# A change to a kernel

A Trainium2 kernel in raw Bass. Each change is traced through the code before it is run; then its result is given, and at the end why.

## The inputs

From the reference program:

~~~python
D_MODEL = 1024
BATCH = 1
SEQ = 256
DEPTH = 2
D_CONV_A = 512
CONV_A_WIDTH = 3
D_CONV_B = 512
CONV_B_WIDTH = 31
N_HEADS = 16
HEAD_DIM = 64
D_ATTN = N_HEADS * HEAD_DIM
BLOCK_Q = 128
N_GROUPS = 4
EXPERTS_PER_GROUP = 8
N_EXPERTS = N_GROUPS * EXPERTS_PER_GROUP
TOP_K = 2
D_EXPERT = 512
ROW_CHUNK = 256
LN_EPS = 1e-5
DEEPNORM_ALPHA = (2 * DEPTH) ** 0.25
DEEPNORM_BETA = (8 * DEPTH) ** -0.25
N_EVEN = (DEPTH + 1) // 2
N_ODD = DEPTH // 2
D_IN_EVEN = 3 * D_CONV_A + 2 * D_CONV_B
D_MIX_EVEN = D_CONV_A + D_CONV_B
RMS_EPS = 1e-6
ROPE_THETA = 500000.0
SSD_HEAD_DIM = 64
SSD_D_INNER = D_MODEL
SSD_HEADS = SSD_D_INNER // SSD_HEAD_DIM
SSD_GROUPS = 4
SSD_D_STATE = 128
SSD_CONV = 4
SSD_CHUNK = 256
SSD_CONV_DIM = SSD_D_INNER + 2 * SSD_GROUPS * SSD_D_STATE
DIL_PAIRS = ((128, 1), (512, 4), (2048, 16))
DIL_HEAD_DIM = 64
DIL_HEADS_PER_GROUP = 8
DIL_HEADS = DIL_HEADS_PER_GROUP * len(DIL_PAIRS)
DIL_QKV = DIL_HEADS * DIL_HEAD_DIM
MOBA_HEAD_DIM = 64
def setup_inputs(seed=0):
    out = dict(first_inputs(seed))
    for name, value in second_inputs(seed + 1).items():
        if name != "x":
            out[name + "_2"] = value
    return out
def setup_inputs(seed=0):
    import zlib
    import numpy as np
    out = dict(_drawn_inputs(seed))
    spreads = {}
    factors = {'even_conv_b_bias': 3.97,
     'even_norm_b_b': 7.411,
     'router_group_b': 8.0,
     'router_expert_b': 6.291,
     'even_conv_b_2': 6.188,
     'even_q_norm_2': 8.0,
     'even_k_norm_2': 8.0,
     'odd_norm_w_2': 5.751,
     'odd_q_norm_2': 8.0,
     'odd_k_norm_2': 8.0}
    for name, (base, spread) in spreads.items():
        noise = np.random.default_rng([zlib.crc32(name.encode()), seed]).standard_normal(out[name].shape)
        drawn = base * np.exp(spread * noise) if base else spread * noise
        out[name] = jnp.asarray(drawn.astype(out[name].dtype))
    for name, factor in factors.items():
        out[name] = (out[name] * factor).astype(out[name].dtype)
    return out
~~~

## The kernel

This version passes the check below. Parts that the changes do not touch are left out, as marked.

~~~python
from contextlib import ExitStack
import numpy as np
import concourse.bass as bass
from concourse import mybir
F32 = mybir.dt.float32
I32 = mybir.dt.int32
ALU = mybir.AluOpType
ACT = mybir.ActivationFunctionType
AX = mybir.AxisListType.X
P = 128
TOK = 256
D = 1024
KT = D // P
# ... lines 14 to 52 left out
TURNS = ["x0", "x1", "x2", "x3", "h4", "qk0", "qk1", "qk2", "h5", "qk3", "qk4"]
# ... lines 54 to 63 left out
SSD_TABLES = [
    ("upto", P), ("ssd_add", HEAD_COLS), ("att_add", 4 * HEAD_COLS), ("cos", 16), ("sin", 16),
    ("dt_w", KT * 16), ("conv2_w", 64), ("conv2_b", 16), ("norm4", 8), ("norm5", 8),
# ... lines 67 to 113 left out
def build(nc, a, out, first=0, last=5):
    on = range(first, last + 1)
    turns = [n for n in TURNS if int({"x": n[1:], "h": n[1:], "q": "4" if n in
             ("qk0", "qk1", "qk2") else "5"}[n[0]]) in on]
    turn = {n: k for k, n in enumerate(turns)}
# ... lines 119 to 143 left out
    with ctx:
# ... lines 145 to 147 left out
        def sem(name):
            if name not in sems:
                sems[name] = ctx.enter_context(nc.semaphore(name))
            return sems[name]
        ring = sb("ring", RING * SLOT_WORDS)
        con = sb("tables_sb", EARLY + SLOT_WORDS)
# ... lines 154 to 159 left out
        def bank(b):
            return ps[:, b, :]
        def C(name):
            return con[:, CONST[name][0]:CONST[name][1]]
# ... lines 164 to 173 left out
        xT = xT_w.rearrange("p (k t) -> p k t", k=KT)
# ... lines 175 to 211 left out
        moved_T = sem("moved_T")
# ... lines 213 to 488 left out
        def _(pool):
            step = Steps(pool, "pool_step")
            def rotate(grp, gains):
                mul = ALU.mult
                for w in range(2):
# ... lines 494 to 521 left out
                    pool.sem_inc(sem("at_qk"), 1)
# ... lines 523 to 534 left out
                        pool.wait_ge(sem("late_in"), 16 * ((first == CONV) + (first < STICK) + 1))
# ... lines 536 to 542 left out
        def _(pe):
            def transposes(name, src, ready=lambda t, kk: None, tiles=(0, 1), at=range(4)):
                for b in [2 * t + kk for t in tiles for kk in range(2)]:
                    t, kk = b // 2, b % 2
                    ready(t, kk)
                    for j in range(4):
                        k = 4 * kk + j
                        ins = pe.transpose(bank(at[b])[:, j * P:(j + 1) * P],
                                           src[:, t, k * P:(k + 1) * P], ident)
                    ins.then_inc(transposed, 1)
            def wait_T(name, n=4):
                pe.wait_ge(moved_T, 4 * turn[name] + n)
# ... lines 555 to 561 left out
            def channels(g, b0):
                arrive(pe, g)
                w = slot8[slot(g)]
                for m in range(4):
                    o = ps[:, b0 + m // 2, (m % 2) * TOK:(m % 2 + 1) * TOK]
                    for k in range(KT):
                        ins = pe.matmul(o, w[:, k, m * P:(m + 1) * P], xT[:, k, :],
                                        start=(k == 0), stop=(k == KT - 1))
                ins.then_inc(chunk_done, 1)
            def tokens(g, b0):
                arrive(pe, g)
                w = slot8[slot(g)]
                for t in range(2):
                    for k in range(KT):
                        ins = pe.matmul(bank(b0 + t), xT[:, k, t * P:(t + 1) * P], w[:, k, :],
# ... lines 577 to 582 left out
            def residual(t, n):
                pe.matmul(bank(2 * t + n), C("alpha"), x[:, t, n * 512:(n + 1) * 512],
                          start=True, stop=False, skip_group_check=True)
            def output_tile(g0, n_chunks, mixT, c, t, parts=(0, 1)):
# ... lines 587 to 589 left out
                for n in parts:
                    for k in range(4):
                        ins = pe.matmul(bank(2 * t + n), mixT[:, 4 * c + k, t * P:(t + 1) * P],
# ... lines 593 to 606 left out
            def conv_mixers():
                g = base[CONV]
                pe.wait_ge(sem("padded"), 1)
                for _ in range(4):
                    pe.matmul(ps[:, 7, 0:TOK], xT[:, 0, 0:P], xT[:, 0, :], start=True, stop=True,
# ... lines 612 to 616 left out
                for k0, k1 in PIECES:
                    if k0:
                        pe.wait_ge(sem("piece_in" if k1 < KT else "late_in"), 16)
                    for m in range(4):
                        for k in range(k0, k1):
                            ins = pe.matmul(ps[:, m, 0:TOK], w[:, k, m * P:(m + 1) * P],
                                            xT[:, k, :], start=(k == 0), stop=(k == KT - 1),
# ... lines 624 to 650 left out
            def moe_round(tag, rnd, chunk, arrived, peeled, place, closing=None):
# ... lines 652 to 670 left out
                def quad(i, chunk_at, opening=False, closing=None):
# ... lines 672 to 712 left out
                    def put_back(t, n):
                        return pe.matmul(bank(2 * t + n), back[:, t * P:(t + 1) * P],
# ... lines 715 to 785 left out
            def experts(stage, layer):
                no, name = layer_no(stage), f"x{stage}"
                rw = C("router_w").rearrange("p (l k n) -> p l k n", l=2, k=KT)
                def router(t):
                    for k in range(KT):
# ... lines 791 to 796 left out
                        ins = pe.matmul(ps[:, 6, t * 36:(t + 1) * 36],
                                        xT[:, k, t * P:(t + 1) * P], rw[:, layer, k, :],
# ... lines 799 to 856 left out
                with pe.If(n > SLOTS):
                    pe.sem_inc(sem(f"m{layer}_more_chunk"), 1)
# ... lines 859 to 868 left out
            def stick_breaking():
# ... lines 870 to 877 left out
                def quarter(c, q):
# ... lines 879 to 882 left out
                    if c < 5:
                        for k in range(KT):
                            ins = pe.matmul(ps[:, 6 + q // 2, (q % 2) * TOK:(q % 2 + 1) * TOK],
                                            w[:, k, q * P:(q + 1) * P], xT[:, k, :],
                                            start=(k == 0), stop=(k == KT - 1))
                    else:
                        t = q // 2
                        for k in range(4 * (q % 2), 4 * (q % 2) + 4):
                            ins = pe.matmul(bank(6 + t), xT[:, k, t * P:(t + 1) * P], w[:, k, :],
# ... lines 892 to 894 left out
                def out(t, k):
# ... lines 896 to 903 left out
                    for n in range(2):
                        ins = pe.matmul(bank(STICK_OUT[t] + n), sk_mixT[:, k, t * P:(t + 1) * P],
# ... lines 906 to 925 left out
                        pe.wait_ge(sem("late_in"), 16 * ((first == CONV) + 1))
# ... lines 927 to 963 left out
                for t in range(2):
                    for k in range(KT):
                        ins = pe.matmul(bank(4 + t), xT[:, k, t * P:(t + 1) * P], w[:, k, :],
# ... lines 967 to 1023 left out
            def half(kind, g, part, b, ks=range(KT)):
# ... lines 1025 to 1031 left out
                if kind == "gate":
# ... lines 1033 to 1035 left out
                    for m in ms:
                        for k in range(KT):
                            ins = pe.matmul(ps[:, b + part, (m % 2) * TOK:(m % 2 + 1) * TOK],
                                            w[:, k, m * P:(m + 1) * P], xT[:, k, :],
                                            start=(k == 0), stop=(k == KT - 1))
                else:
                    for k in ks:
                        ins = pe.matmul(bank(b + part), xT[:, k, part * P:(part + 1) * P],
# ... lines 1044 to 1046 left out
            def seven(g, n):
# ... lines 1048 to 1064 left out
                x1, x2 = xT[:, :, 0:P], xT[:, :, P:TOK]
# ... lines 1066 to 1175 left out
            def ssd_dilated():
# ... lines 1177 to 1181 left out
                transposes("h4", at_h, ready, (0,))
                transposes("h4", at_h, ready, (1,))
                wait_T("h4")
# ... lines 1185 to 1188 left out
                    pe.wait_ge(sem("late_in"), 16 * ((first == CONV) + (first < STICK) + 1))
                for t in range(2):
                    for k in range(KT):
                        ins = pe.matmul(ps[:, 0, t * 16:(t + 1) * 16], xT[:, k, t * P:(t + 1) * P],
# ... lines 1193 to 1210 left out
                def turn_x(u):
# ... lines 1212 to 1214 left out
                    for j in range(4):
                        ins = pe.transpose(bank(2 + u % 2)[:, j * P:(j + 1) * P],
# ... lines 1217 to 1279 left out
                        some(shares.pop(0))
                    if 2 <= n < SSD_HEADS // 2:
                        square_sums(n - 2)
                    if n >= 1:
                        y(n - 1)
                    if n in (0, 2, 4, SSD_HEADS // 2):
                        some(shares.pop(0))
                square_sums(SSD_HEADS // 2 - 2)
                square_sums(SSD_HEADS // 2 - 1)
                attention(0, [(kind, g + 9 + n) for n, kind in enumerate("qkv")], opening=True)
                attention(1, [(kind, g + 12 + n) for n, kind in enumerate("qkv")])
                def early(c):
                    pe.wait_ge(sem("at_proj"), projected[0])
                    pe.wait_ge(sem("ss_y"), 2)
                    output_tile(g + 16, 3, mixT12, c, 0)
                attention(2, [("gate", g + 15)], [lambda: early(0), lambda: early(1)])
                output_tile(g + 16, 3, mixT12, 0, 1)
                pe.wait_ge(sem("at_weighed"), 2)
                pe.wait_ge(sem("at_o_moved"), 6)
                pe.wait_ge(sem("at_pT_moved"), 24)
                weights_T(0, 4)
                weights_T(1, 6)
                output_tile(g + 16, 3, mixT12, 1, 1, parts=(0,))
                pe.wait_ge(sem("at_wT_used"), 1)
                weights_T(2, 4)
                output_tile(g + 16, 3, mixT12, 1, 1, parts=(1,))
                pe.wait_ge(sem("at_mixT"), 1)
                output(g + 16, 3, mixT12, 2)
            def block_attention():
                g = base[MOBA]
                def ready(t, kk):
                    pe.wait_ge(sem(f"h_ready{t}"), (2 if SSD in on else 0) + kk + 1)
                transposes("h5", at_h, ready, (0,))
# ... lines 1313 to 1319 stand in the diff
                for part in range(2):
                    half("gate", g + 3, part, 6)
                no = 1 if SSD in on else 0
                attention(g_no(3), [(kind, g + 4 + n) for n, kind in enumerate("qkv")],
                          opening=True)
                def first_weights():
                    pe.wait_ge(sem("at_weighed"), 2 * no + 1)
                    pe.wait_ge(sem("at_proj"), projected[0])
                    weights_T(0, 0)
                def gate(m):
                    if m == 0:
                        pe.wait_ge(sem("at_wT_used"), spreads[0])
                    half("gate", g + 7, m // 2, 0, range(2, KT) if m % 2 else range(0, 2))
                def early():
                    pe.wait_ge(sem("at_proj"), projected[0])
                    pe.wait_ge(sem("at_mixT"), no + 1)
                    output_tile(g + 8, 2, mixT12, 0, 0)
                attention(g_no(4), [], turned=first_weights,
                          fills=[lambda: gate(0), lambda: gate(1), lambda: gate(2),
                                 lambda: gate(3), early])
                output_tile(g + 8, 2, mixT12, 0, 1, parts=(0,))
                pe.wait_ge(sem("at_weighed"), 2 * no + 2)
                pe.wait_ge(sem("at_pT_moved"), 8 * (g_no(4) + 1))
                weights_T(1, 4)
                output_tile(g + 8, 2, mixT12, 0, 1, parts=(1,))
                pe.wait_ge(sem("at_mixT"), no + 2)
                output(g + 8, 2, mixT12, 1)
            if first != CONV:
                pe.wait_ge(const_in, 32)
            run = {CONV: conv_mixers, MOE0: lambda: experts(MOE0, 0), STICK: stick_breaking,
                   MOE1: lambda: experts(MOE1, 1), SSD: ssd_dilated, MOBA: block_attention}
            for stage in on:
                run[stage]()
        @block.scalar
        def _(act):
# ... lines 1355 to 1360 left out
            def move_T(name, dst, scale=1.0, banks=None, order=range(4), moved=moved_T,
                       at=range(4)):
                for b in banks or (0, 1):
                    act.wait_ge(transposed, 4 * turn[name] + order.index(b) + 1)
                    kk = b % 2
                    act.activation(dst[:, 4 * kk:4 * kk + 4, (b // 2) * P:(b // 2 + 1) * P],
                                   bank(at[b]).rearrange("p (k c) -> p k c", k=4), ACT.Copy,
                                   scale=scale).then_inc(moved, 1)
            def done(g):
                act.wait_ge(chunk_done, g + 1)
            def root(n, at=0):
# ... lines 1372 to 1374 left out
                step.run(act.activation(y, root_w[:, at:at + n], ACT.Ln, scale=-2.0))
                act.activation(y, y, ACT.Exp, scale=-0.5).then_inc(sem("norm_act"), 1)
            def two_banks(b):
                return ps[:, b:b + 2, :]
            def conv_mixers():
                g = base[CONV]
                move_T("x0", xT, banks=(0, 2))
                for c in range(2):
                    done(g + c)
                    src = bank(6).rearrange("p (m t) -> p m t", m=2) if c else ps[:, 0:2, 0:TOK]
# ... lines 1385 to 1390 left out
                for m in (2, 3):
                    act.activation(cv_g[:, m, :], cv_gpad[:, m, 0:TOK], ACT.Identity,
                                   bias=C("conv_bb")[:, m:m + 1], scale=taps[:, m, 0:1])\
                        .then_inc(sem("cv_act_out"), 1)
                done(g + 2)
                act.activation(cv_a.rearrange("p (b m) t -> p b (m t)", b=2), two_banks(4),
                               ACT.Copy).then_inc(sem("cv_act_out"), 1)
                taps = C("conv_a").rearrange("p (m k) -> p m k", m=4)
                act.wait_ge(sem("cv_stages"), 1)
                for m in range(4):
                    act.activation(cv_y[:, m, :], cv_apad[:, m, 0:TOK], ACT.Copy,
                                   scale=taps[:, m, 0:1]).then_inc(sem("cv_act_out"), 1)
# ... lines 1403 to 1406 left out
                for m in range(4):
                    act.activation(cv_mixT[:, 4 + m, :], cv_g[:, m, :], ACT.Silu,
                                   bias=C("norm_b")[:, m:m + 1], scale=C("norm_g")[:, m:m + 1])\
# ... lines 1410 to 1414 left out
            def moe_round(tag, rnd, chunk, first_chunk):
# ... lines 1416 to 1420 left out
                def move_xg(count, ks=slice(4, 8), words=slice(0, 512)):
                    act.wait_ge(s("gathered"), count)
                    act.activation(xg[:, ks, :],
                                   ps[:, 7, words].rearrange("p (k s) -> p k s", s=P),
                                   ACT.Copy).then_inc(s("xg_high"), 1)
# ... lines 1426 to 1429 left out
                def quad(i, closing=False):
                    def move_hidden(e):
                        act.wait_ge(s("turning"), i * QUAD + (n2 * QUAD + e + 1))
                        act.activation(hidT[:, e, :], ps[:, 4 + e % 2, 0:P],
                                       ACT.Copy).then_inc(s("hidden_turned"), 1)
# ... lines 1435 to 1441 left out
                    act.activation(back, ps[:, 4, 0:TOK], ACT.Copy).then_inc(s("back_moved"), 1)
# ... lines 1443 to 1445 left out
                    if closing:
                        act.wait_ge(sem("ln_rows"), 2 * rnd + 1)
                        act.activation(lnr[:, 0, :].rearrange("p (n c) -> p n c", n=2),
                                       two_banks(4), ACT.Copy).then_inc(sem("ln_gain_moved"), 1)
# ... lines 1450 to 1452 left out
                    act.activation(yg[:, 0:512], bank(6), ACT.Copy).then_inc(s("yg_moved"), 1)
# ... lines 1454 to 1457 left out
            def experts(stage, layer):
                move_T(f"x{stage}", xT, banks=(0, 1))
                if stage != first:
                    root(1, 1)
                move_T(f"x{stage}", xT, banks=(2,), moved=sem("router_fed"))
                act.wait_ge(sem("router_fed"), layer_no(stage))
                act.sem_inc(moved_T, 1)
# ... lines 1465 to 1480 left out
            def stick_breaking():
                g = base[STICK]
                if turned_raw:
                    for t in range(2):
                        roots[0] += 1
                        act.wait_ge(sem("norm_dve"), roots[0])
                        act.activation(x[:, t, 512:], bank(2 * t + 1), ACT.Identity,
                                       bias=shift[:, t, 0:1], scale=rstd[:, t, 0:1])\
                            .then_inc(sem("norm_act"), 1)
                    cols = C("ffn_cols")
                    for b in (0, 2):
                        act.wait_ge(transposed, 4 * turn["x2"] + b + 1)
                        for k in range(4):
                            ins = act.activation(
                                xT[:, k, (b // 2) * P:(b // 2 + 1) * P],
                                bank(b)[:, k * P:(k + 1) * P], ACT.Identity,
                                bias=cols[:, KT + k:KT + k + 1], scale=cols[:, k:k + 1])
                        ins.then_inc(moved_T, 1)
                else:
                    move_T("x2", xT)
                def take(c):
# ... lines 1502 to 1504 left out
                    if kind == 2:
                        ins = act.activation(sk_v[:, :, half * 512:(half + 1) * 512],
                                             two_banks(b), ACT.Copy)
                    else:
                        m = KT * kind + 4 * half
                        ins = act.activation(
                            sk_qk[:, m:m + 4].rearrange("p (b m) t -> p b (m t)", b=2),
                            two_banks(b), ACT.Copy, scale=1.0 if kind else 0.125)
                    ins.then_inc(sem("sk_taken"), 1)
                def log_part(pr):
                    act.wait_ge(sem("sk_az"), pr + 1)
                    step.run(act.activation(sk_l[:, pr % 2], sk_l[:, pr % 2], ACT.Exp,
                                            scale=-1.0))
# ... lines 1518 to 1523 left out
                for n in range(SB_PAIRS):
# ... lines 1525 to 1537 left out
                    act.activation(sk_mixT[:, n, :], ps[:, 3, c:c + TOK], ACT.Copy)\
# ... lines 1539 to 1546 left out
            def keep(g, n):
# ... lines 1548 to 1551 left out
                act.activation(kept[n], ps[:, b + (n == 1), 0:TOK], ACT.Copy)\
# ... lines 1553 to 1562 left out
            def head_root(grp, kind):
# ... lines 1564 to 1566 left out
                act.activation(head_y[:, w], head_y[:, w], ACT.Exp, scale=-0.5)\
                    .then_inc(sem("head_y"), 1)
            def attention(grp, out_g, ahead, between=lambda pr: None, late=False):
                if grp in (0, g_no(3)):
                    move_T(qk_turn(grp), at_qkT, gain_of(grp, 0), (0, 2), at=qk_banks(grp))
                else:
                    move_T(qk_turn(grp), at_qkT, gain_of(grp, 0), (2, 0), (2, 3, 0, 1), at=qk_banks(grp))
# ... lines 1574 to 1586 left out
                def move_pT(pr):
# ... lines 1588 to 1591 left out
                    act.activation(at_pT[:, 0, :], ps[:, 4, 0:HEAD_COLS], ACT.Copy)\
# ... lines 1593 to 1609 left out
                if grp != g_no(3):
                    keep(q, 1)
                exps(0)
                if grp == g_no(3):
                    keep(q, 1)
                keep(q, 2)
                move_pT(0)
                between(0)
                exps(1)
                move_pT(1)
                between(1)
                squared(grp + 1, "q")
                keep(k, 0)
                exps(2)
                keep(k, 1)
                head_root(grp + 1, "q")
                keep(k, 2)
                move_pT(2)
                exps(3)
                squared(grp + 1, "k")
                move_pT(3)
                keep(v, 0)
                head_root(grp + 1, "k")
                keep(v, 1)
                keep(v, 2)
            def spread(grp):
                act.activation(at_wx[grp % 2].rearrange("p t (h d) -> p (t h) d", d=64),
                               at_wt[:, grp].rearrange("p t h -> p (t h)").unsqueeze(2)
                               .broadcast_to([P, 16, 64]), ACT.Copy).then_inc(sem("at_wx"), 1)
            def rms(stage):
                for t in range(2):
                    wait_x(act, stage, (t,))
# ... lines 1642 to 1650 stand in the diff
                    act.wait_ge(sem("ss_a"), 1)
                    step.run(act.activation(dt_v[2], dt_v[1], ACT.Exp, scale=-1.0))
                    act.activation(dt_v[3], dt_v[2], ACT.Ln, bias=ones[:, 0:1])\
                        .then_inc(sem("ss_soft"), 1)
                    act.activation(dt_v[4][:, 0, :], C("a_log"), ACT.Exp).then_inc(sem("ss_soft"), 1)
                w, b = C("conv2_w").rearrange("p (m k) -> p m k", k=4), C("conv2_b")
                for c in range(4):
                    if c == 2:
                        soft_dt()
                    done(g + c)
                    for m in range(4):
                        src = ps[:, 4 + 2 * (c % 2) + m // 2, (m % 2) * TOK:(m % 2 + 1) * TOK]
                        k = 4 * c + m
                        if c >= 2 and m == 0:
                            act.wait_ge(sem("ss_conv"), 4 * (c - 1))
                        act.activation(ss_pad[:, c % 2, m, 3:3 + TOK], src, ACT.Copy)\
                            .then_inc(sem("ss_taken"), 1)
                        act.activation(xa[:, k, :], src, ACT.Identity, bias=b[:, k:k + 1],
                                       scale=w[:, k, 3:4]).then_inc(sem("ss_taken"), 1)
                silu_table()
                for m in range(16):
                    act.wait_ge(sem("ss_conv"), m + 1)
                    act.activation(xa[:, m, :], xa[:, m, :], ACT.Silu).then_inc(sem("ss_silu"), 1)
                for c in range(2):
                    done(g + 4 + c)
                    act.activation(ss_z[:, 4 * c:4 * c + 4, :]
                                   .rearrange("p (b m) t -> p b (m t)", b=2), two_banks(4 + 2 * c),
                                   ACT.Silu).then_inc(sem("ss_z"), 1)
                roots_table()
                for q, b in enumerate(SSD_BANKS):
                    act.wait_ge(sem("ss_bc"), q + 1)
                    act.activation(ss_cb[:, q, :], ps[:, b, 0:HEAD_COLS], ACT.Copy)\
                        .then_inc(sem("ss_cb"), 1)
                def square(pr):
# ... lines 1685 to 1692 left out
                        act.activation(ss_arg[:, h % 2, :], ss_arg[:, h % 2, :], ACT.Exp)\
                            .then_inc(sem("ss_e"), 1)
                    c = g + 6 + n // 2
                    if n in (0, 2, 4):
                        keep(c, 0)
                        keep(c, 1)
                    if n in (2, 4):
                        squared(0, "qk"[(n - 2) // 2])
                    if n >= 1:
                        square(n - 1)
                    if n in (0, 2, 4):
                        keep(c, 2)
                    if n in (3, 5):
                        head_root(0, "qk"[(n - 3) // 2])
                square(SSD_HEADS // 2 - 1)
                def between(pr):
                    if pr == 0:
                        roots[0] += 1
                        act.wait_ge(sem("norm_dve"), roots[0])
                        step.run(act.activation(ss_root[1], ss_root[0], ACT.Ln, scale=-2.0))
                        act.activation(ss_root[1], ss_root[1], ACT.Exp, scale=-0.5)\
                            .then_inc(sem("norm_act"), 1)
                attention(0, 0, [(kind, g + 9 + n) for n, kind in enumerate("qkv")], between)
                attention(1, 1, [(kind, g + 12 + n) for n, kind in enumerate("qkv")])
                attention(2, 2, [("gate4", g + 15)])
                roots_table()
                act.wait_ge(sem("at_weighed"), 1)
                act.activation(at_em, at_em, ACT.Exp).then_inc(sem("at_em_exp"), 1)
                act.wait_ge(sem("at_weighed"), 2)
                spread(0)
                spread(1)
                act.wait_ge(sem("at_wT"), 1)
                spread(2)
# ... lines 1726 to 1731 stand in the diff
                squared(n, "q")
                keep(g + 1, 0)
                keep(g + 1, 1)
                head_root(n, "q")
                keep(g + 1, 2)
                squared(n, "k")
                keep(g + 2, 0)
                keep(g + 2, 1)
                head_root(n, "k")
                keep(g + 2, 2)
                take("gate5", g + 3, 6)
                roots_table()
                attention(n, 0, [(kind, g + 4 + c) for c, kind in enumerate("qkv")])
                no = 1 if SSD in on else 0
                act.wait_ge(sem("at_weighed"), 2 * no + 1)
                spread(0)
                attention(n + 1, 1, [("gate6", g + 7)], late=True)
                act.wait_ge(sem("at_weighed"), 2 * no + 2)
                spread(1)
            if first != CONV:
                act.wait_ge(const_in, 32)
            run = {CONV: conv_mixers, MOE0: lambda: experts(MOE0, 0), STICK: stick_breaking,
                   MOE1: lambda: experts(MOE1, 1), SSD: ssd_dilated, MOBA: block_attention}
            for stage in on:
                run[stage]()
        @block.vector
        def _(dve):
            step = Steps(dve, "dve_step")
            mul, add, sub, eq = ALU.mult, ALU.add, ALU.subtract, ALU.is_equal
            roots = [0]
            def two_banks(b):
                return ps[:, b:b + 2, :]
            def move_T(name, dst, banks=(2, 3), column=None, order=range(4), at=range(4),
                       gain=None):
                for b in banks:
                    kk = b % 2
                    dve.wait_ge(transposed, 4 * turn[name] + order.index(b) + 1)
                    o = dst[:, 4 * kk:4 * kk + 4, (b // 2) * P:(b // 2 + 1) * P]
                    i = bank(at[b]).rearrange("p (k c) -> p k c", k=4)
                    if gain is not None:
                        ins = dve.tensor_scalar(o, i, gain, 0.125, mul, mul)
                    elif column is None:
                        ins = dve.tensor_copy(o, i)
                    else:
                        f = column[:, 4 * kk:4 * kk + 4].unsqueeze(2).broadcast_to([P, 4, P])
                        ins = dve.tensor_tensor(o, i, f, mul)
                    ins.then_inc(moved_T, 1)
# ... lines 1779 to 1784 left out
            def root_begin(o, i, scale, eps, at=0):
                v, y, w = root_parts(o, at)
                dve.tensor_scalar(v, i, -0.5 * scale, -0.5 * eps, mul, add)\
# ... lines 1788 to 1800 left out
            def inv_root(o, i, scale, eps):
                root_end(o, root_begin(o, i, scale, eps))
# ... lines 1803 to 1807 left out
            def half_statistics(at, t, n):
                step.add(dve.bn_stats(stats[:, t, n, :], bank(at[t] + n)))
            def layer_norm(stage, before_last=lambda: None):
# ... lines 1811 to 1835 left out
                def scaled(t):
# ... lines 1837 to 1841 left out
                    for n in range(2):
                        part = x[:, t, n * 512:(n + 1) * 512]
                        bias = lnr[:, 1, n * 512:(n + 1) * 512] if mixer else bank(6 + n)
# ... lines 1845 to 1849 left out
                if stage == MOE0 and turned_raw:
                    arrived(1)
                    statistics(1)
                    for t in range(2):
# ... lines 1854 to 1857 left out
                        dve.tensor_scalar(x[:, t, 0:512], bank(2 * t), mv[:, t, 0:1],
# ... lines 1859 to 1887 left out
            def conv_mixers():
                g = base[CONV]
                dve.memset(xT[:, 0, :], 0.0).then_inc(sem("padded"), 1)
                step.add(dve.memset(cv_gpad[:, :, 0:CONV_B - 1], 0.0))
                step.add(dve.memset(cv_apad[:, :, 0:CONV_A - 1], 0.0))
                move_T("x0", xT, banks=(1, 3))
                sig = cv_sig.rearrange("p (m t) -> p m t", m=4)
                def gated(c):
                    dve.wait_ge(chunk_done, g + c + 1)
                    dve.wait_ge(sem("cv_act_out"), c + 1)
                    src = bank(7).rearrange("p (m t) -> p m t", m=2) if c else ps[:, 2:4, 0:TOK]
# ... lines 1899 to 1917 left out
                dve.sem_inc(sem("cv_stages"), 1)
# ... lines 1919 to 1942 left out
            def moe_round(tag, rnd, chunk, first_chunk, weigh=None):
# ... lines 1944 to 1961 left out
                def quad(i, closing=False):
# ... lines 1963 to 1984 left out
                    dve.tensor_copy(yg[:, 512:], bank(7)).then_inc(s("yg_moved"), 1)
# ... lines 1986 to 1989 left out
            def experts(stage, layer):
                no = layer_no(stage)
                dve.memset(rankm[:, :, 32:], 0.0).then_inc(sem("padded"), 1)
                move_T(f"x{stage}", xT, banks=(3,))
# ... lines 1994 to 2065 left out
                with dve.If(n > SLOTS):
# ... lines 2067 to 2079 left out
                    for t in range(2):
                        dve.bn_stats(stats[:, t, 0, :], bank(2 * t))\
# ... lines 2082 to 2087 left out
            def stick_breaking():
                g = base[STICK]
                if turned_raw:
                    cols = C("ffn_cols")
                    for b in (1, 3):
                        dve.wait_ge(transposed, 4 * turn["x2"] + b + 1)
                        for k in range(4, 8):
                            ins = dve.tensor_scalar(
                                xT[:, k, (b // 2) * P:(b // 2 + 1) * P],
                                bank(b)[:, (k - 4) * P:(k - 3) * P], cols[:, k:k + 1],
                                cols[:, KT + k:KT + k + 1], mul, add)
                        ins.then_inc(moved_T, 1)
# ... lines 2100 to 2108 left out
                else:
                    move_T("x2", xT)
# ... lines 2111 to 2144 left out
                    dve.wait_ge(sem("late_in"), 16 * ((first == CONV) + 1))
# ... lines 2146 to 2149 left out
                    if n + 1 < SB_PAIRS:
                        masked(n + 1)
                    logs(n)
                    if n + 1 < SB_PAIRS:
                        magnitude(n + 1)
                        soft(n + 1)
                    if n == 5:
                        add_residual(STICK, 1, STICK_OUT[1])
                    elif n == 6:
                        dve.wait_ge(chunk_done, g + 7)
                        add_residual(STICK, 0, STICK_OUT[0])
                layer_norm(STICK)
            rms_begun = {}
            def rms_begin(no, t):
                dve.wait_ge(sem("h_sq"), 2 * (no - 1) + t + 1)
                rms_begun[no, t] = root_begin(rms_r[:, t], mv[:, t, 0:1], 1.0 / D, RMS_EPS, 2 + t)
            def rms_norm(no, t):
                root_end(rms_r[:, t], rms_begun[no, t], 2 + t)
                for n in range(2):
                    c = slice(n * 512, (n + 1) * 512)
                    dve.tensor_scalar(at_h[:, t, c], x[:, t, c], rms_r[:, t, 0:1], None, mul)\
                        .then_inc(sem(f"h_ready{t}"), 1)
            def mean_squares(grp, kind):
                w = int(kind == "k")
                dve.wait_ge(sem("at_sq"), 2 * grp + w + 1)
                if grp:
                    dve.wait_ge(sem("at_qk"), 2 * (grp - 1) + w + 1)
                step.run(dve.tensor_reduce(head_w[:, w].rearrange("p t h -> p (t h)"),
                                           sq_words(grp).rearrange("p (h d) -> p h d", d=64),
                                           AX, add))
                dve.tensor_scalar(head_v[:, w], head_w[:, w], 1.0 / 64, RMS_EPS, mul, add)\
                    .then_inc(sem("head_v"), 1)
            def x_sums(name):
                low, high = slice(0, 4), slice(4, 8)
                x1, x2 = xT[:, :, 0:P], xT[:, :, P:TOK]
                n0 = 13 if name == "h5" and SSD in on else 0
                dve.wait_ge(moved_T, 4 * turn[name] + 4)
                for n, (a_, b_, op) in enumerate(((x2[:, low], x2[:, high], add),
                                                  (x_sum[0], x1[:, low], sub),
                                                  (x1[:, high], x_sum[1], sub),
                                                  (x1[:, low], x2[:, low], sub))):
                    if n in (1, 2):
                        dve.wait_ge(sem("added"), n0 + n)
                    dve.tensor_tensor(x_sum[n], a_, b_, op).then_inc(sem("added"), 1)
            summed = [0]
            def w_sums(upto):
                for n in range(summed[0], min(upto, 4 * len(sevens))):
                    summed[0] = n + 1
                    c, q = divmod(n, 4)
                    w = slot8[slot(sevens[c])]
                    if q == 0:
                        arrive(dve, sevens[c])
                    if n >= W_SUMS:
                        c6, q6 = divmod(n - W_SUMS, 4)
                        if q6 == 3:
                            dve.wait_ge(chunk_done, sevens[c6] + 1)
                        else:
                            dve.wait_ge(sem("product"), 6 * c6 + FREED_AT[q6])
                    if q in (1, 3):
                        dve.wait_ge(sem("w_sums"), n if q == 1 else n - 1)
                    w11, w12, w21, w22 = (w[:, 4 * a_:4 * a_ + 4, TOK * b_:TOK * b_ + TOK]
                                          for a_ in range(2) for b_ in range(2))
                    a_, b_ = ((w12, w11), (w22, w_sum[(n - 1) % W_SUMS]), (w22, w12),
                              (w21, w_sum[(n - 2) % W_SUMS]))[q]
                    dve.tensor_tensor(w_sum[n % W_SUMS], a_, b_, sub).then_inc(sem("w_sums"), 1)
            def corner(g):
                c, b = seven_no[g], seven_bank(g)
                o11, o22, cross, kind, grp = seven_out(g)
                dve.wait_ge(sem("product"), 6 * c + 5)
                dve.wait_ge(sem("kept"), 3 * c + 2)
                dve.tensor_tensor(kept[1], kept[1], ps[:, b + 1, TOK:], add)\
                    .then_inc(sem("added"), 1)
                if kind == 2 and grp:
# ... lines 2223 to 2230 left out
            def crossed(g):
# ... lines 2232 to 2234 left out
                dve.tensor_tensor(seven_out(g)[2], kept[2].unsqueeze(1).broadcast_to([P, 2, TOK]),
                                  bank(b + 1).rearrange("p (n c) -> p n c", n=2), add)\
                    .then_inc(sem("at_proj"), 1)
            def attention(grp, out_g, mask, g_ahead=None, between=lambda pr: None,
                          last=lambda: None, turned=lambda: None):
                if grp in (0, g_no(3)):
                    move_T(qk_turn(grp), at_qkT, (1, 3), at=qk_banks(grp), gain=gain_of(grp, 1))
                else:
                    move_T(qk_turn(grp), at_qkT, (3, 1), order=(2, 3, 0, 1), at=qk_banks(grp),
# ... lines 2244 to 2267 left out
                def move_o(b):
                    dve.wait_ge(sem("at_mixed"), 4 * grp + 2 * b + 2)
                    dve.tensor_copy(at_oT[:, out_g, 2 * b:2 * b + 2, :],
                                    bank(6 + b).rearrange("p (k t) -> p k t", k=2))\
# ... lines 2272 to 2299 left out
                move_pT(0)
                masked(1)
                corner(q)
                w_ahead(10)
                front(q)
                crossed(q)
                move_pT(1)
                between(1)
                masked(2)
                w_ahead(13)
                mean_squares(grp + 1, "q")
                move_pT(2)
                between(2)
                masked(3)
                w_ahead(16)
                corner(k)
                front(k)
                crossed(k)
                move_o(0)
                mean_squares(grp + 1, "k")
                move_pT(3)
                between(3)
                last()
                move_o(1)
                corner(v)
                front(v)
                crossed(v)
            def ssd_dilated():
                g = base[SSD]
                if MOE1 not in on:
                    rms_begin(1, 0)
                rms_norm(1, 0)
                rms_begin(1, 1)
# ... lines 2333 to 2339 stand in the diff
                d = dt_v
                def steps():
                    dve.wait_ge(sem("ss_dt"), 1)
                    step.run(dve.tensor_tensor(
                        d[0], ps[:, 0, 0:32].rearrange("p (t h) -> p t h", t=2),
                        C("dt_b").unsqueeze(1).broadcast_to([P, 2, 16]), add))
                    dve.scalar_tensor_tensor(d[1], d[0], -1.0, d[0], mul, ALU.max)\
                        .then_inc(sem("ss_a"), 1)
                    dve.wait_ge(sem("ss_soft"), 2)
                    step.run(dve.scalar_tensor_tensor(d[6], d[0], 0.0, d[3], ALU.max, add))
                    dve.scalar_tensor_tensor(d[5], d[6], -1.0,
                                             d[4][:, 0:1, :].broadcast_to([P, 2, 16]), mul, mul)\
                        .then_inc(sem("ss_a"), 1)
                w = C("conv2_w")
                for c in range(4):
                    if c == 2:
                        steps()
                    for m in range(4):
                        k = 4 * c + m
                        dve.wait_ge(sem("ss_taken"), 2 * k + 2)
                        for j in range(2):
                            step.run(dve.scalar_tensor_tensor(
                                xa[:, k, :], ss_pad[:, c % 2, m, j:j + TOK],
                                w[:, 4 * k + j:4 * k + j + 1], xa[:, k, :], mul, add))
                        dve.scalar_tensor_tensor(
                            xa[:, k, :], ss_pad[:, c % 2, m, 2:2 + TOK],
                            w[:, 4 * k + 2:4 * k + 3], xa[:, k, :], mul, add)\
                            .then_inc(sem("ss_conv"), 1)
                dve.wait_ge(sem("ss_cs"), 1)
                step.run(dve.tensor_scalar(
                    d[7], ps[:, 1, 0:32].rearrange("p (t h) -> p t h", t=2), -1.0, None, mul))
                for p0 in (0, 64):
                    dve.tensor_copy(ss_csT[p0:p0 + 16, :], ps[p0:p0 + 16, 1, 64:64 + TOK])\
                        .then_inc(sem("ss_csT"), 1)
                hd = [P, 8, 64]
                for u in range(4):
# ... lines 2376 to 2379 left out
                    dve.tensor_tensor(
                        ss_x[:, t, (u % 2) * 512:(u % 2 + 1) * 512]
                        .rearrange("p (h d) -> p h d", d=64),
                        bank(2 + u % 2).rearrange("p (h d) -> p h d", d=64),
# ... lines 2384 to 2433 left out
                dve.sem_inc(sem("norm_dve"), 1)
                dve.sem_inc(sem("ss_y"), 1)
                roots[0] += 1
                ss_rooted = roots[0]
                def between(pr):
# ... lines 2439 to 2444 left out
                    else:
# ... lines 2446 to 2451 left out
                        dve.sem_inc(sem("ss_y"), 1)
# ... lines 2453 to 2466 left out
                dve.tensor_tensor(wt3, em3, ls.unsqueeze(1).broadcast_to([P, 3, 16]), mul)\
                    .then_inc(sem("at_weighed"), 1)
                dve.wait_ge(sem("at_o_moved"), 6)
                for q in range(3):
                    o = at_oT[:, q].rearrange("p (b k) t -> p b (k t)", b=2)
                    dve.wait_ge(sem("at_wT"), q + 1)
                    dve.tensor_tensor(o, o, two_banks(6 if q == 1 else 4), mul)\
                        .then_inc(sem("at_wT_used"), 1)
                    dve.wait_ge(sem("at_wT_used"), q + 1)
                    if q:
                        step.run(dve.tensor_tensor(at_oT[:, 0], at_oT[:, 0], at_oT[:, q], add))
                dve.wait_ge(sem("at_proj"), 10)
                dve.tensor_tensor(mixT12[:, 8:12, :], at_oT[:, 0], at_g4, mul)\
                    .then_inc(sem("at_mixT"), 1)
                if MOBA in on:
                    w_sums(36 + 4)
                def normed(t):
                    rms_begin(2, t)
                    rms_norm(2, t)
                finish(SSD, normed if MOBA in on else lambda t: None)
            def finish(stage, after=lambda t: None):
                for t in range(2):
                    if t == 0:
                        dve.wait_ge(tile_out, out_no(stage))
                    else:
                        dve.wait_ge(chunk_done, base[stage] + STAGE_CHUNKS[stage])
                    xt = x[:, t].rearrange("p (n c) -> p n c", n=2)
                    dve.tensor_tensor(xt, two_banks(2 * t), xt, add).then_inc(x_ready[t], 1)
                    after(t)
            def block_attention():
                g = base[MOBA]
                two = SSD in on
                if not two:
# ... lines 2500 to 2506 stand in the diff
                c = 4 * seven_no[g]
                w_sums(c + 10)
                corner(g)
                front(g)
                crossed(g)
                w_sums(c + 12)
                mean_squares(n, "q")
                corner(g + 1)
                front(g + 1)
                crossed(g + 1)
                mean_squares(n, "k")
                w_sums(c + 14)
                corner(g + 2)
                w_sums(c + 16)
                front(g + 2)
                crossed(g + 2)
                def reciprocals(grp):
                    dve.wait_ge(sem("at_p"), 16 * (n + grp + 1))
                    dve.reciprocal(at_wt[:, grp], at_den[:, grp]).then_inc(sem("at_weighed"), 1)
                def spread_out(grp):
                    o = at_oT[:, grp].rearrange("p (b k) t -> p b (k t)", b=2)
                    wT = (3 if two else 0) + grp + 1
                    dve.wait_ge(sem("at_o_moved"), 2 * (n + grp + 1))
                    dve.wait_ge(sem("at_wT"), wT)
                    dve.tensor_tensor(o, o, two_banks(4 * grp), mul).then_inc(sem("at_wT_used"), 1)
                def mixed(grp):
                    dve.wait_ge(sem("at_wT_used"), (3 if two else 0) + grp + 1)
                    dve.wait_ge(sem("at_proj"), (10 if two else 0) + 4 * (grp + 1))
                    dve.tensor_tensor(mixT12[:, 4 * grp:4 * grp + 4, :], at_oT[:, grp],
                                      at_g5[:, 4 * grp:4 * grp + 4], mul)\
                        .then_inc(sem("at_mixT"), 1)
                attention(n, 0, causal, g + 4, last=lambda: reciprocals(0))
# ... lines 2539 to 2579 left out
def tables(a):
# ... lines 2581 to 2584 left out
    def column(v):
# ... lines 2586 to 2590 left out
    put("conv_bb", column(a["even_conv_b_bias"][0]))
    put("norm_g", column(a["even_norm_b_g"][0]))
    put("norm_b", column(a["even_norm_b_b"][0]))
    w = np.concatenate([a["router_group_w"], a["router_expert_w"]], 2)
    put("router_w", w.reshape(2, KT, P, 36).transpose(2, 0, 1, 3))
    put("ffn_cols", np.concatenate([column(a["ln_ffn_g"][0]), column(a["ln_ffn_b"][0])], 1))
# ... lines 2597 to 2600 left out
    put("conv2_b", column(a["even_conv_b_2"][0]))
    put("norm4", column(a["even_norm_w_2"][0]))
    put("norm5", column(a["odd_norm_w_2"][0]))
    put("ssd_norm", column(a["even_ssd_norm_w_2"][0]))
    put("dt_b", row(a["even_dt_bias_2"][0]))
    put("a_log", row(a["even_a_log_2"][0]))
    put("d_skip", column(np.repeat(a["even_d_skip_2"][0], 64)))
# ... lines 2608 to 2630 left out
~~~

## The check

Each version is built for the chip and then run in the instruction-level simulator with its race detector on. The run must end, and the outputs must be finite and agree with the reference within bounds. A version can fail by a data race, a semaphore race, a deadlock, NaN or inf, wrong values, a read of memory that it has not written, or a refusal by the build. The simulator fills memory that was never written with NaN and refuses most reads of bytes that still belong to an earlier tile. The race detector takes semaphore waits and drains, with what follows from them, as order. Queue order serves between TensorE's matmuls and transposes, except in the row-tile case below; on another engine it does not order a compute instruction's write after an earlier compute instruction's read, whatever the distance. It also counts as data races, when nothing orders them, two engines on one PSUM bank and 32-partition quadrant, reads included; two matmuls from different row tiles of one tiling mode into one bank and quadrant; and two Pool instructions in which different Q7 cores both read or both write the same 16 partitions, the cores being counted from each operand's start partition. A wait on an engine's compute instruction covers its earlier compute instructions. Most reads of SBUF or PSUM bytes last written under another tensor's name are refused, padding included.

## Change 1, to the kernel above

~~~diff
--- before.py
+++ after.py
@@ -1313,7 +1313,7 @@
                 if SSD in on:
                     keep_warm(7)
                 transposes("h5", at_h, ready, (1,))
-                wait_T("h5")
+                wait_T("h5", 2)
                 for c in range(3):
                     for n in range(7):
                         seven(g + c, n)
@@ -1642,9 +1642,16 @@
                     act.activation(junk[:, t, :], x[:, t, :], ACT.Square,
                                    accum_out=mv[:, t, 0:1]).then_inc(sem("h_sq"), 1)
                     root(1, 2 + t)
+            def move_scaled(name, column):
+                act.wait_ge(transposed, 4 * turn[name] + 2)
+                for k in range(4):
+                    ins = act.activation(xT[:, 4 + k, 0:P], bank(1)[:, k * P:(k + 1) * P], ACT.Copy,
+                                         scale=column[:, 4 + k:5 + k])
+                ins.then_inc(moved_T, 1)
             def ssd_dilated():
                 g = base[SSD]
                 rms(SSD)
+                move_scaled("h4", C("norm4"))
                 if first < SSD:
                     act.wait_ge(sem("late_in"), 16 * ((first == CONV) + (first < STICK) + 1))
                 def soft_dt():
@@ -1726,6 +1733,7 @@
             def block_attention():
                 g = base[MOBA]
                 rms(MOBA)
+                move_scaled("h5", C("norm5"))
                 n = g_no(3)
                 for c in range(3):
                     keep(g, c)
@@ -2333,7 +2341,7 @@
                 rms_norm(1, 1)
                 if first < SSD:
                     dve.wait_ge(sem("late_in"), 16 * ((first == CONV) + (first < STICK) + 1))
-                move_T("h4", xT, range(4), C("norm4"))
+                move_T("h4", xT, (0, 2, 3), C("norm4"))
                 x_sums("h4")
                 pad0 = ss_pad[:, :, :, 0:3].rearrange("p b m t -> p (b m) t")
                 step.run(dve.memset(pad0, 0.0))
@@ -2500,7 +2508,7 @@
                     for t in range(2):
                         rms_begin(1, t)
                         rms_norm(1, t)
-                move_T("h5", xT, range(4), C("norm5"))
+                move_T("h5", xT, (0, 2, 3), C("norm5"))
                 causal = C("att_add")[:, 3 * HEAD_COLS:]
                 n, no = g_no(3), (1 if two else 0)
                 x_sums("h5")
~~~

### Trace

1. The hunks, in order.
 - PE, `block_attention`: `wait_T("h5")` becomes `wait_T("h5", 2)`, so the threshold on `moved_T` falls from `4*turn["h5"]+4` to `+2`.
 - ACT: new `move_scaled`. It waits for `transposed` at `4*turn+2`, reads `bank(1)` and a table column, writes `xT[:, 4:8, 0:P]`, and adds 1 to `moved_T`.
 - ACT, `ssd_dilated`: the call `move_scaled("h4", C("norm4"))` goes between `rms(SSD)` and the `late_in` wait.
 - ACT, `block_attention`: the call `move_scaled("h5", C("norm5"))` goes after `rms(MOBA)`.
 - DVE, h4: `move_T` takes banks (0, 2, 3) in place of 0 to 3.
 - DVE, h5: the same.

2. Counts first. Per turn, DVE's `move_T` now increments three times and ACT's `move_scaled` once, because `ins.then_inc(moved_T, 1)` stands after its loop. The total is 4, as before. `x_sums` waits for `4 * turn[name] + 4`, and PE's h4 wait keeps n=4. No total falls short.

3. Contents of the new move. Trips k=0..3 read `bank(1)[:, k*128:(k+1)*128]`, write `xT[:, 4+k, 0:128]`, and take scale `column[:, 4+k:5+k]`. DVE's version for b=1 had kk=1, `dst[:, 4:8, 0:128]` and factor `column[:, 4:8]`. These are the same elements. `norm4` has 8 columns, so the last slice 7:8 fits. A `[P,1]` scale pointer from SBUF and a PSUM source are ordinary for ScalarE, and the conv code scales by `taps[:, m, 0:1]` in the same way. The increment is on the fourth ACTIVATE, and a wait on an instruction covers its earlier ones.

4. Are bank 1's transposes complete when ACT reads? In `transposes`, tiles (0,) gives b=0, then b=1, one increment each. `4*turn+2` is therefore reached only after b=1, and PE completes in program order. Tile 1 then writes banks 2 and 3, DVE reads 0, 2 and 3, and ACT reads bank 1 alone. That closes for banks 0 to 3, taking `at_h` with its default `at=range(4)`.

5. Is the overwrite of `xT` safe against old readers? PE's earlier matmuls on `xT` precede the h4 and h5 transposes in its queue, and TensorE's writes complete in issue order. DVE's earlier `x_sums` reads of h4 precede its `h_ready0` increments for h5, which PE waits for before transposing. ACT's wait on `transposed` inherits both orders.

6. Who writes `C("norm4")` before ACT reads it? `SSD_TABLES` lists `("norm4", 8)` along with `dt_w` and `conv2_w`. In the full run first=0. The consumers gate on `late_in`: DVE has `dve.wait_ge(sem("late_in"), 16 * ((first == CONV) + (first < STICK) + 1))` directly before `move_T("h4", ..., C("norm4"))`. That threshold is 16*(1+1+1)=48. PE has the same threshold before the product into `ps[:, 0, t*16:(t+1)*16]`. ACT has it too, but the new call stands one line above it:
 `rms(SSD)`
 `move_scaled("h4", C("norm4"))`
 `if first < SSD:` / `act.wait_ge(sem("late_in"), ...)`
 So ACT reads `norm4` before its own wait for the load that brings it.

7. Does another chain order that read after the load? ACT's waits before the read are these.
 - `wait_x` in `rms`, on DVE's `x_ready` from the MOE1 normalisation.
 - The root exchange through `norm_dve`, from `rms_begin(1, 0)` and `rms_begin(1, 1)`.
 - `transposed` at `+2`.
 The last comes from PE after `h_ready0`, which DVE raises in `rms_norm(1, 0)`. All of these DVE instructions stand before DVE's `late_in` wait. PE's threshold-48 wait follows `wait_T("h4")`, after the transposes. The STICK waits for `late_in` use 16*2=32, one load fewer.
 No printed wait orders ACT's read after the third load. The Trainium skill's DMA page says only the full semaphore count shows that the data has landed, so an early issue does not help. The DMA's issue lines are left out, so its timing is unknown, but the happens-before order does not depend on timing. The DMA's write of `con` and ACT's read of the `norm4` columns are unordered. This is a data race.

8. Is `norm5` exposed too? It is loaded in the same table list, and ACT has passed its `late_in` wait in SSD before reaching MOBA. That wait closes it.

9. Now `wait_T("h5", 2)`. Which increments reach +2? DVE moves bank 0, then bank 2, then bank 3; ACT moves bank 1. The value +2 can come from DVE's banks 0 and 2, or from DVE's bank 0 and ACT's bank 1. No wait ties ACT's move to DVE's second one: DVE's b=2 waits for `transposed` at +3, not for ACT.
 In the usual schedule ACT is early, since tile 0 is transposed while DVE normalises tile 1. Nothing enforces it.

10. What does PE read after +2? The body of `seven` is left out. The sums in `x_sums` (x2 low+high, minus x1 low, and so on) suggest that the direct products include x1 low and x1 high, that is banks 0 and 1, with `x_sum` products held by `added`. If x1 high is read after a +2 made of DVE's banks 0 and 2, and before any wait that follows ACT's move, it is unordered with ACT's write. Whatever `seven` reads, the wait itself can be met by different increments, which is a semaphore race. It comes a whole stage after step 6's read.

11. Deadlock is not produced. ACT's new wait needs only tile 0's transposes, whose inputs DVE supplies after `rms_begin` and ACT's own roots. ACT finishes `rms` before `move_scaled`, so DVE's `rms_norm(no, 1)` does not depend on the new move. The later `x_sums` wait of +4 is then met by ACT's single increment.

12. Two faults stand. The first met is in SSD: the `norm4` read on ACT ahead of the `late_in` wait that guards it, unordered on every schedule by the printed lines. The second is the ambiguous +2 in MOBA, a semaphore race with a possible data race behind it. Stale columns could also give wrong values, but the unordered access comes before that. The forecast is a data race, with the semaphore race as the alternative should an unseen line order the table load.

Verdict before the run: it fails with a data race (chance of passing: 5 in 100).

### Result

The version failed with a data race.

~~~text
RaceCondition: Single-core race (core 0)
READ(tables_sb) without proper synchronization with prior op WRITE(tables_sb) that updates late_in to 48, but this READ only waited on late_in >= 32. The prior op is SDMA packets on HWDGE queue of SP (qSPDynamicHW) engines 0,1,2,3,4,5,6,7,8,9,10,11,12,13,14,15 (#233 on engine 0).
Prior Instruction I-679 :  SP DMACopy out=[dt.float32@tables_sb_set+1404:[[5500, 128], [1, 2420]]] in=[dt.float32@in_tables_set+1404:[[4612, 128], [1, 2420]]] queue=qSPDynamicHW mode=Copy oob_is_err=True cce_op=AluOpType.bypass single_packet=False ant_dge_precooked=True  update:S[late_in]+=16
Current Instruction I-6402 : ACT Activation wait:S[transposed]>=18 out=[dt.float32@spare_set+1024:[[4096, 128], [1, 128]]] in=[dt.float32@ps_set+512:[[4096, 128], [1, 128]], 0, dt.float32@tables_sb_set+3696:[[5500, 128], [1, 1]], 0] func=ActivationFunctionType.Copy 
~~~

## Trying a fix

Step 6 found it: I-6402 is ACT's `move_scaled("h4", C("norm4"))`, reading `tables_sb` word 3696 inside I-679's load of 2420 words from 1404. ACT had waited only for `late_in` 32, not 48; moving the call below that wait supplies the order. Step 9's ambiguous `+2` in `wait_T("h5", 2)` is mended too, by waiting for all four moves.

~~~diff
--- before.py
+++ after.py
@@ -1314,5 +1314,5 @@
                     keep_warm(7)
                 transposes("h5", at_h, ready, (1,))
-                wait_T("h5", 2)
+                wait_T("h5")
                 for c in range(3):
                     for n in range(7):
@@ -1652,7 +1652,7 @@
                 g = base[SSD]
                 rms(SSD)
-                move_scaled("h4", C("norm4"))
                 if first < SSD:
                     act.wait_ge(sem("late_in"), 16 * ((first == CONV) + (first < STICK) + 1))
+                move_scaled("h4", C("norm4"))
                 def soft_dt():
                     act.wait_ge(sem("ss_a"), 1)
~~~

ACT now reads `norm4` after `late_in` reaches 48, and its later `norm5` read inherits that order. DVE already needs the same load before its own h4 moves, so no deadlock is expected. PE takes all four h5 moves, three from DVE and one from ACT, so no increment is ambiguous. ACT keeps bank 1 in both stages. The remaining risk is a left-out user of `xT` or bank 1 that DVE's old order covered. Chance of passing: 91 in 100.

The patched version passed the check.

The pass confirms the two hunks together; neither ran alone, and the patched version was not run on a chip. The moved call cures the reported race and keeps ACT's share of both moves. Restoring `wait_T("h5")` removes the ambiguous count but gives up PE's early start at `+2`. A narrower place is DVE's h5 `move_T`, split so that bank 2 waits for ACT's bank 1; that was not run and rests on the left-out `seven`.

## Why change 1 failed

A read that is to see bytes that a DMA writes must be ordered after that write has landed, which a wait for the DMA's full count gives. The message applies this rule, and the Trainium skill's DMA page supports it. Before the change DVE read `norm4` directly after its own wait for that count; the change put the read on ACT one line above ACT's own wait for it. A chip could read wrong gains if the load is late; no run on a chip tried this.

The trace in hindsight. The forecast was right. Steps 6 and 7 decided it, and they hold. Step 7's lack of any other order rested partly on left-out lines; the message's "only waited on late_in >= 32" settles it.

The second fault, the `+2` that DVE's banks 0 and 2 or DVE's 0 and ACT's 1 can meet, was not reported, since the run stopped earlier. By the code the two ways are real; whether the detector refuses them was not run. The patched version lacks it, because PE waits there for all four increments. Step 10's reading of `seven` was a guess from left-out lines.

To carry over. When a read of DMA-loaded table words moves to another engine, check that a wait on that engine above the read orders it after the load's full count, either a wait for that count or one on something ordered after it. When one turn's increments are split between two engines, check that every increment which a wait does not count is ordered after the wait or after the increments that it counts.
